# A change to a kernel

A Trainium2 kernel in Tile for eight cores. Each change is traced through the code before it is run; then its result is given, and at the end why.

## The inputs

From the reference program:

~~~python
D_MODEL = 1024
BATCH = 1
SEQ = 1024
DEPTH = 1
MIX_WIDTH = D_MODEL
GDN_WIDTH = MIX_WIDTH // 2
GDN_HEAD_DIM = 64
GDN_HEADS = GDN_WIDTH // GDN_HEAD_DIM
GDN_CHUNK = 64
CONV_K = 5
SGU_WIDTH = MIX_WIDTH - GDN_WIDTH
SGU_GROUPS = 4
SGU_GROUP_DIM = SGU_WIDTH // SGU_GROUPS
SGU_CHUNK = 128
FF_DIM = 4 * D_MODEL
EPS = 1e-6
SPLIT_SIZES = (GDN_WIDTH, GDN_WIDTH, GDN_WIDTH, GDN_WIDTH,
               GDN_HEADS, GDN_HEADS, GDN_HEADS, GDN_HEADS,
               SGU_WIDTH, SGU_WIDTH)
SPLIT_POINTS = tuple(int(s) for s in np.cumsum(SPLIT_SIZES)[:-1])
IN_COLS = sum(SPLIT_SIZES)
kernel_name = "hybrid_gdn_sgu_encoder_block"
_first_inputs = setup_float32
_narrow_inputs = setup_float32
~~~

The reference program's inputs, by name, type and shape, before any split over the cores:

~~~text
x: bfloat16 [1, 1024, 1024]
norm_mix: bfloat16 [1, 1024]
w_in: bfloat16 [1, 1024, 3104]
conv_w: bfloat16 [1, 5, 1536]
a_log_fwd: bfloat16 [1, 8]
dt_bias_fwd: bfloat16 [1, 8]
a_log_bwd: bfloat16 [1, 8]
dt_bias_bwd: bfloat16 [1, 8]
gdn_norm: bfloat16 [1, 64]
sgu_v_norm: bfloat16 [1, 4, 128]
sgu_w: bfloat16 [1, 4, 128, 128]
sgu_b: bfloat16 [1, 4, 128]
sgu_out_norm: bfloat16 [1, 4, 128]
w_out: bfloat16 [1, 1024, 1024]
norm_ffn: bfloat16 [1, 1024]
w_ff1: bfloat16 [1, 1024, 4096]
w_ff2: bfloat16 [1, 4096, 1024]
norm_final: bfloat16 [1024]
~~~

## The kernel

This version passes the check below.

~~~python
from contextlib import ExitStack
import numpy as np
import ml_dtypes
from concourse import bass, mybir
AF = mybir.ActivationFunctionType
ALU = mybir.AluOpType
AX = mybir.AxisListType
BF = mybir.dt.bfloat16
F32 = mybir.dt.float32
EPS = 1e-6
LEVELS = (1, 2, 4, 8, 16, 32)
def input_shard_spec():
    head = (None, ("core_a", "core_b", "hbm"))
    return {
        "a_log_fwd": head,
        "a_log_bwd": head,
        "dt_bias_fwd": head,
        "dt_bias_bwd": head,
    }
def _consts():
    i = np.arange(128)
    same = (i[:, None] // 64) == (i[None, :] // 64)
    gt = i[:, None] > i[None, :]
    lt = i[:, None] < i[None, :]
    eq = i[:, None] == i[None, :]
    pm = (i % 64)[:, None]
    c = np.arange(64)[None, :]
    parts = {
        "ls0": same & gt,
        "ls1": same & lt,
        "ui0": same & (lt | eq),
        "ui1": same & (gt | eq),
        "ones_bd": same,
        "uc0": pm <= c,
        "uc1": pm >= c,
        "mb0": np.where(c >= pm, 0.0, -1000.0),
        "mb1": np.where(c <= pm, 0.0, -1000.0),
        "i64": pm == c,
        "fold64": i[:, None] % 64 == i[None, :] % 64,
        "fold32": i[:, None] % 32 == i[None, :] % 32,
    }
    for d in range(2):
        parts["nt%d" % d] = -1.0 * ((pm // 2 == c // 2) & (c % 2 == 1 - d) & (pm % 2 == d))
    for b in LEVELS[1:]:
        for d in range(2):
            cc = np.array([x for x in range(64) if (x // b) % 2 == d])[None, :]
            parts["nm%d_%d" % (b, d)] = -1.0 * ((pm // (2 * b) == cc // (2 * b)) & ((pm // b) % 2 == 1 - d))
    off, cols, at = {}, [], 0
    for k, v in parts.items():
        v = np.asarray(v, dtype=np.float32)
        off[k] = (at, v.shape[1])
        cols.append(v)
        at += v.shape[1]
    early = [eq, i[:, None] == (i[None, :] + 64) % 128, (i[:, None] // 64) == np.arange(2)[None, :]]
    early = np.concatenate([np.asarray(v, dtype=np.float32) for v in early], axis=1)
    return np.concatenate(cols, axis=1).astype(ml_dtypes.bfloat16), off, early.astype(ml_dtypes.bfloat16)
def kernel(tc, ins, outs):
    nc = tc.nc
    carr, coff, iarr = _consts()
    cdram = nc.inline_tensor(carr, name="kconsts")
    idram = nc.inline_tensor(iarr, name="kident")
    x = ins["x"][0]
    w_in = ins["w_in"][0].rearrange("(k p) c -> p k c", p=128)
    ET = mybir.EngineType
    with ExitStack() as es:
        pool = es.enter_context(tc.sbuf_pool(name="sb", bufs=1))
        pp = es.enter_context(tc.psum_pool(name="ps", bufs=8))
        rpool = es.enter_context(tc.sbuf_pool(name="rot", bufs=2))
        wpool = es.enter_context(tc.sbuf_pool(name="wpool", bufs=11))
        es.enter_context(tc.manual_schedule(engines={ET.PE, ET.Activation, ET.DVE, ET.SP}))
        OFF = {"ot0": "ts0", "ot1": "ts1", "ot2": "xs1", "f64": "E4_0", "f32": "E4_1", "hrb": "E2_0", "y1": "E2_1", "osq": "th0", "sj": "rb", "svr": "th1", "svg": "dr1", "WQ": "cdiag", "QQ": "xdiag", "PT": "wgs", "mixT": "th2", "vnr": "dr0", "gn": "xs0", "gated": "junk", "junk2": "junk", "hT": "act", "ffT": "u1", "wg": "u1", "xp": "u2", "x2": "u2", "x2b": "tok", "x2l": "xoT", "junk3": "sq", "rh": "xsum", "uw": "uw2"}
        def S(name, shape, dt=BF):
            return pool.tile(shape, dt, name=name, tag=OFF.get(name, name))
        def R(name, shape, dt=BF):
            return rpool.tile(shape, dt, name=name, tag={"rl": "xsq", "rh": "xsum"}.get(name, name))
        def PS(shape, dt=F32, name="ps"):
            return pp.tile(shape, dt, name=name, tag="ps")
        def W(name, shape):
            return wpool.tile(shape, BF, name=name, tag="w")
        V, A, G, T = nc.vector, nc.scalar, nc.gpsimd, nc.tensor
        mm = T.matmul
        wg = S("wg", [128, 8, 256])
        wgate_all = S("wgate_all", [128, 8, 32])
        xT_ = [W("xT%d" % h, [128, 4, 1024]) for h in range(2)]
        def xT(k):
            return xT_[k // 4][:, k % 4, :]
        cst = S("cst", [128, carr.shape[1]])
        ident_t = S("ident", [128, 258])
        ident, swap, oneblk = ident_t[:, 0:128], ident_t[:, 128:256], ident_t[:, 256:258]
        nmr = S("nmr", [8, 128])
        rows = S("rows", [16, 128])
        cwr = S("cwr", [5, 3, 64])
        par = S("par", [128, 4])
        gdn_bc = S("gdn_bc", [128, 64])
        vg_bc = S("vg_bc", [128, 512])
        nfin = [S("nfin64", [128, 512]), S("nfin32", [128, 256])]
        xo = S("xo", [128, 1024])
        sgw = S("sgw", [128, 4, 128])
        w_sv = W("w_sv", [128, 8, 512])
        w_su = W("w_su", [128, 8, 512])
        w_out = [W("wout%d" % h, [128, 4, 1024]) for h in range(2)]
        w1 = [W("w1_%d" % f, [128, 8, 512]) for f in range(8)]
        def C(key):
            a, n = coff[key]
            return cst[:, a:a + n]
        i64 = C("i64")
        for k in range(8):
            nc.sync.dma_start_transpose(out=xT(k), in_=x[:, k * 128:(k + 1) * 128])
        pid_a = nc.scalar.partition_id()
        pid_g = nc.gpsimd.partition_id()
        w_head = w_in[:, :, 0:2048].rearrange("p k (j c) -> p k j c", j=4)[:, :, :, bass.ds(pid_a * 64, 64)]
        for k in range(8):
            nc.scalar.dma_start(out=wg[:, k, :].rearrange("p (j c) -> p j c", j=4), in_=w_head[:, k])
            if k == 0:
                nc.scalar.dma_start(out=nmr[:], in_=ins["norm_mix"][0].rearrange("(k p) -> k p", p=128))
                nc.scalar.dma_start(out=ident_t[:], in_=idram[:, :])
        A.preload_act_table_set("natural_log_exp_and_others")
        zz = S("zz", [128, 512])
        mhalf = S("mhalf", [128, 16], F32)
        G.memset(mhalf[:, 0:8], -0.5)
        G.memset(mhalf[:, 8:16], 0.5)
        V.memset(zz[:], 0.0)
        cw = ins["conv_w"][0]
        G.dma_start(out=cwr[:], in_=cw.rearrange("t (j c) -> t j c", j=3)[:, :, bass.ds(pid_g * 64, 64)])
        G.dma_start(out=wgate_all[:], in_=w_in[:, :, 2048:2080])
        for j, nm in enumerate(("a_log_fwd", "a_log_bwd", "dt_bias_fwd", "dt_bias_bwd")):
            G.dma_start(out=par[:, j:j + 1], in_=ins[nm][0:1, 0:1].to_broadcast([128, 1]))
        pid_s = nc.sync.partition_id()
        nc.sync.dma_start(out=cst[:], in_=cdram[:, :])
        nc.sync.dma_start(out=w_sv[:], in_=w_in[:, :, 2592:3104])
        nc.sync.dma_start(out=w_su[:], in_=w_in[:, :, 2080:2592])
        nc.sync.dma_start(out=xo[:], in_=x[bass.ds(pid_s * 128, 128), :])
        nc.sync.dma_start(out=rows[0:8, :], in_=ins["norm_ffn"][0].rearrange("(k p) -> k p", p=128))
        nc.sync.dma_start(out=rows[8:12, :], in_=ins["sgu_out_norm"][0])
        nc.sync.dma_start(out=rows[12:16, :], in_=ins["sgu_b"][0])
        nc.sync.dma_start(out=sgw[:], in_=ins["sgu_w"][0].rearrange("g t s -> t g s"))
        nc.sync.dma_start(out=gdn_bc[:], in_=ins["gdn_norm"][0:1, :].to_broadcast([128, 64]))
        nc.sync.dma_start(out=vg_bc[:], in_=ins["sgu_v_norm"][0:1].rearrange("a g c -> a (g c)").to_broadcast([128, 512]))
        for h in range(2):
            nc.sync.dma_start(out=w_out[h][:], in_=ins["w_out"][0].rearrange("(k p) c -> p k c", p=128)[:, 4 * h:4 * h + 4, :])
        for f in range(8):
            nc.sync.dma_start(out=w1[f][:], in_=ins["w_ff1"][0].rearrange("(k p) c -> p k c", p=128)[:, :, f * 512:(f + 1) * 512])
            if f == 3:
                for n in range(2):
                    nc.sync.dma_start(out=nfin[0][n * 64:n * 64 + 64, :], in_=ins["norm_final"][n * 512:n * 512 + 512].unsqueeze(0).to_broadcast([64, 512]))
                for n in range(4):
                    nc.sync.dma_start(out=nfin[1][n * 32:n * 32 + 32, :], in_=ins["norm_final"][n * 256:n * 256 + 256].unsqueeze(0).to_broadcast([32, 256]))
        def bc8(ap, n=64):
            return ap.unsqueeze(1).to_broadcast([128, 8, n])
        def sc64(ap):
            return ap.unsqueeze(2).to_broadcast([128, 8, 64])
        epsb = S("epsb", [128, 1], F32)
        ones1 = S("ones1", [128, 1])
        onesm = S("onesm", [128, 128])
        V.memset(epsb[:], EPS)
        V.memset(ones1[:], 1.0)
        V.memset(onesm[:], 1.0)
        def warm(ps, n):
            for _ in range(n):
                mm(ps[:], lhsT=zz[:, 0:128], rhs=zz[:], start=True, stop=True)
        wps = PS([128, 512], name="warm")
        warm(wps, 6)
        nps = PS([128, 8], name="nps")
        nT = S("nT", [128, 8], F32)
        mm(nps[:], lhsT=nmr[:], rhs=ident[0:8, 0:8], start=True, stop=True)
        V.tensor_copy(nT[:], nps[:])
        warm(wps, 1)
        wgs = S("wgs", [128, 8, 256])
        wgate = S("wgate", [128, 8, 4])
        wgate2 = S("wgate2", [128, 8, 4])
        sgn = S("sgn", [128, 4])
        G.tensor_copy(wgate[:], wgate_all[:].rearrange("p k (g h) -> p k g h", h=8)[:, :, :, bass.ds(pid_g, 1)].rearrange("p k g h -> p k (g h)"))
        V.memset(sgn[:, 0:2], -1.0)
        V.memset(sgn[:, 2:4], 1.0)
        Q_, K_, V_, Z_ = range(4)
        ss_b = PS([128, 8], name="ss")
        gt_b = PS([128, 8, 4], name="gt")
        pj = [PS([128, 512], name="pj%d" % j) for j in range(4)]
        rT = S("rT", [128, 16], F32)
        cwT = S("cwT", [128, 3, 5], F32)
        cdiag = S("cdiag", [128, 3, 5, 128])
        xdiag = S("xdiag", [128, 3, 5, 128])
        xoT = S("xoT", [128, 8, 128])
        swT = S("swT", [128, 4, 128])
        xr = S("xr", [128, 1], F32)
        ea = S("ea", [128, 2], F32)
        junk = S("junk", [128, 1024])
        mm(ss_b[:], lhsT=zz[:, 0:128], rhs=zz[:, 0:8], start=True, stop=False)
        mm(gt_b[:].rearrange("p a b -> p (a b)"), lhsT=zz[:, 0:128], rhs=zz[:, 0:32], start=True, stop=False)
        def gates(k):
            for t in range(8):
                mm(gt_b[:, t, :], lhsT=xT(k)[:, t * 128:(t + 1) * 128], rhs=wgate2[:, k, :], start=False, stop=False, skip_group_check=True)
        def scale_w(k):
            V.tensor_scalar(wgs[:, k, :], wg[:, k, :], nT[:, k:k + 1], None, op0=ALU.mult)
        def sumsq_x(xsum):
            for t in range(8):
                mm(ss_b[:, t:t + 1], lhsT=xsum[:, t * 128:(t + 1) * 128], rhs=ones1[:], start=False, stop=False, skip_group_check=True)
        scale_w(0)
        cps = PS([128, 3, 5], name="cps")
        for k in range(8):
            xsq = R("xsq", [128, 1024])
            V.tensor_mul(xsq[:], xT(k), xT(k))
            if k < 7:
                scale_w(k + 1)
            if k % 4:
                xs = R("xsum", [128, 1024])
                V.tensor_add(xs[:], xsum[:], xsq[:])
                xsum = xs
            else:
                xsum = xsq
            if k == 3:
                xsum0 = xsum
                V.tensor_scalar(cwT[:], cps[:], 0.5, None, op0=ALU.mult)
                V.tensor_mul(wgate2[:], wgate[:], sgn[:].unsqueeze(1).to_broadcast([128, 8, 4]))
                V.tensor_mul(wgate2[:], wgate2[:], nT[:].unsqueeze(2).to_broadcast([128, 8, 4]))
            for j in (K_, V_, Q_, Z_):
                for h in range(2):
                    mm(pj[j][h * 64:h * 64 + 64, :], lhsT=wgs[:, k, j * 64:(j + 1) * 64], rhs=xT(k)[:, h * 512:(h + 1) * 512], start=(k == 0), stop=(k == 7))
            if k == 2:
                for j in range(3):
                    for h in (0, 64):
                        mm(cps[h:h + 64, j, :], lhsT=cwr[:, j, :], rhs=ident[0:5, 0:5], start=True, stop=True)
            if k == 4:
                sumsq_x(xsum0)
            if k == 7:
                sumsq_x(xsum)
                mm(ss_b[:], lhsT=zz[:, 0:128], rhs=zz[:, 0:8], start=False, stop=True)
            for kk in {4: (0, 1, 2), 5: (3, 4), 6: (5,), 7: (6, 7)}.get(k, ()):
                gates(kk)
        def scaled(eng, out, in_, f):
            if eng is A:
                A.mul(out, in_, f)
            else:
                eng.tensor_scalar(out, in_, f, None, op0=ALU.mult)
        def tap_mats(eng, j):
            for t in range(5):
                scaled(eng, cdiag[:, j, t, :], ident, cwT[:, j, t:t + 1])
            for t, lo in ((4, 0), (3, 0), (0, 64), (1, 64)):
                scaled(eng, xdiag[:, j, t, lo:lo + 64], swap[:, lo:lo + 64], cwT[:, j, t:t + 1])
        tap_mats(A, K_)
        tap_mats(A, V_)
        for h in range(2):
            G.tensor_mul(xoT[:, 4 * h:4 * h + 4, :], xT_[h][:, :, bass.ds(pid_g * 128, 128)], nT[:, 4 * h:4 * h + 4].unsqueeze(2).to_broadcast([128, 4, 128]))
        mm(gt_b[:].rearrange("p a b -> p (a b)"), lhsT=zz[:, 0:128], rhs=zz[:, 0:32], start=False, stop=True)
        lnx = S("lnx", [128, 8], F32)
        rstd = S("rstd", [128, 8], F32)
        rstb = S("rstb", [128, 8])
        A.activation(ea[:], par[:, 0:2], AF.Exp)
        A.activation(lnx[:], ss_b[:], AF.Ln, bias=epsb[:], scale=1.0 / 1024)
        A.activation(rstb[:], lnx[:], AF.Exp, scale=-0.5)
        A.activation(rstd[:], lnx[:], AF.Exp, scale=-0.5)
        G.tensor_copy(xr[:], rstd[:, bass.ds(pid_g, 1)])
        svp = PS([128, 512], name="svp")
        def sv_proj(ks):
            for k in ks:
                mm(svp[:], lhsT=xoT[:, k, :], rhs=w_sv[:, k, :], start=(k == 0), stop=(k == 7))
        sv_proj(range(0, 1))
        rb = S("rb", [128, 512])
        rbp = PS([128, 512], name="rbp")
        for t in range(4):
            for h in range(2):
                mm(rbp[h * 64:h * 64 + 64, t * 128:(t + 1) * 128], lhsT=rstb[:, h * 4 + t:h * 4 + t + 1].to_broadcast([128, 64]), rhs=ident, start=True, stop=True)
        A.copy(rb[:], rbp[:])
        sv_proj(range(1, 6))
        gy = S("gy", [128, 8, 4], F32)
        ga = S("ga", [128, 8, 4], F32)
        V.tensor_mul(gy[:], gt_b[:], rstd[:].unsqueeze(2).to_broadcast([128, 8, 4]))
        V.tensor_add(gy[:, :, 2:4], gy[:, :, 2:4], par[:, 2:4].unsqueeze(1).to_broadcast([128, 8, 2]))
        A.activation(ga[:], gy[:], AF.Abs)
        A.activation(ga[:], ga[:], AF.Exp, scale=-1.0)
        A.activation(ga[:], ga[:], AF.Ln, bias=1.0)
        A.preload_act_table_set("exp_and_others")
        xp = S("xp", [128, 4, 516])
        G.memset(xp[:, :, 0:2], 0.0)
        G.memset(xp[:, :, 514:516], 0.0)
        def xpm(j, scale=rb):
            V.tensor_mul(xp[:, j, 2:514], pj[j][:], scale[:])
        xpm(K_)
        sp = S("sp", [128, 8, 4], F32)
        V.scalar_tensor_tensor(sp[:], gy[:], 0.0, ga[:], op0=ALU.max, op1=ALU.add)
        gf = S("gf", [128, 4, 8], F32)
        ghi = S("ghi", [128, 4, 8])
        glo = S("glo", [128, 4, 8])
        for d in range(2):
            V.tensor_scalar(gf[:, d, :], sp[:, :, 2 + d], ea[:, d:d + 1], -1.0, op0=ALU.mult, op1=ALU.mult)
        V.tensor_scalar(gf[:, 2:4, :], sp[:, :, 0:2].rearrange("p t d -> p d t"), -1.0, None, op0=ALU.mult)
        V.tensor_copy(ghi[:], gf[:])
        V.tensor_sub(glo[:], gf[:], ghi[:])
        dr = [S("dr%d" % d, [128, 8, 64]) for d in range(2)]
        V.tensor_mul(dr[0][:], bc8(C("uc0")), sc64(ghi[:, 0, :]))
        V.tensor_mul(dr[1][:], bc8(C("uc1")), sc64(ghi[:, 1, :]))
        tap_mats(G, Q_)
        act = S("act", [128, 4, 512])
        th = [S("th%d" % j, [128, 512], F32) for j in range(4)]
        cps2 = {}
        def conv(j, taps=range(5)):
            if 0 in taps:
                cps2[j] = PS([128, 512], name="cp%d" % j)
            cp = cps2[j]
            for t in taps:
                mm(cp[:], lhsT=cdiag[:, j, t, :], rhs=xp[:, j, t:t + 512], start=(t == 0), stop=(t == 4))
            if 4 in taps:
                for (t, n) in ((4, 2), (3, 1)):
                    mm(cp[0:64, 512 - n:512], lhsT=xdiag[:, j, t, 0:64], rhs=xp[:, j, 2:2 + n], start=False, stop=True, skip_group_check=True)
                for (t, n) in ((0, 2), (1, 1)):
                    mm(cp[64:128, 0:n], lhsT=xdiag[:, j, t, 64:128], rhs=xp[:, j, 514 - n:514], start=False, stop=True, skip_group_check=True)
                tanh(j, cp)
        def tanh(j, cp):
            A.activation(th[j][:], cp[:], AF.Tanh)
        def silu(j, cp):
            V.scalar_tensor_tensor(act[:, j, :], th[j][:], 1.0, cp[:], op0=ALU.add, op1=ALU.mult)
        ssn = {}
        def sumsq(j):
            ssn[j] = PS([128, 4, 2], name="ssn")
            for t in range(4):
                mm(ssn[j][:, t, :], lhsT=sq[:, j, t * 128:(t + 1) * 128], rhs=oneblk, start=True, stop=True)
        def ss8(j):
            return ssn[j][:].rearrange("p t h -> p h t")
        def v8(ap):
            return ap.rearrange("p (h t) -> p h t", h=2)
        def gram(src):
            dst = [PS([128, 4, 64], name="gram") for _ in range(2)]
            for t in range(4):
                for (h, r) in ((0, 0), (1, 64), (0, 64), (1, 0)):
                    c0 = t * 128 + r
                    mm(dst[h][r:r + 64, t, :], lhsT=act[h * 64:h * 64 + 64, K_, c0:c0 + 64], rhs=act[h * 64:h * 64 + 64, src, c0:c0 + 64], start=True, stop=True)
            return dst
        conv(K_)
        silu(K_, cps2[K_])
        sq = S("sq", [128, 2, 512])
        V.tensor_mul(sq[:, K_], act[:, K_], act[:, K_])
        xpm(V_)
        ecum = S("ecum", [128, 2, 3, 8], F32)
        gam = S("gam", [128, 2, 8, 64])
        beta = S("beta", [128, 2, 8], F32)
        dps = []
        for d in range(2):
            dp = PS([128, 8, 64], name="dp%d" % d)
            mm(dp[:], lhsT=ident, rhs=bc8(C("mb%d" % d)), start=True, stop=False)
            mm(dp[:], lhsT=ident, rhs=sc64(ghi[:, 2 + d, :]), start=False, stop=False)
            mm(dp[:], lhsT=ident, rhs=sc64(glo[:, 2 + d, :]), start=False, stop=False)
            mm(dp[:], lhsT=C("ls%d" % d), rhs=dr[d][:], start=False, stop=True)
            if d == 0:
                sv_proj(range(6, 7))
                gg = gram(K_)
                sv_proj(range(7, 8))
                sumsq(K_)
            A.activation(gam[:, d], dp[:], AF.Exp)
        cum = PS([128, 2, 3, 8], name="cum")
        for d in range(2):
            for n, key in enumerate(("ui%d" % d, "ls%d" % d, "ones_bd")):
                mm(cum[:, d, n, :], lhsT=C(key), rhs=ghi[:, d, :], start=True, stop=False)
                mm(cum[:, d, n, :], lhsT=C(key), rhs=glo[:, d, :], start=False, stop=True)
        A.activation(ecum[:], cum[:], AF.Exp)
        A.activation(beta[:], gf[:, 2:4, :], AF.Exp)
        svr = S("svr", [128, 512], F32)
        A.copy(svr[:], svp[:])
        A.preload_act_table_set("gelu_and_others")
        su = S("su", [128, 4, 128])
        sv = S("sv", [128, 4, 128])
        vss = S("vss", [128, 2, 4], F32)
        vr = S("vr", [128, 2, 4], F32)
        sj = S("sj", [128, 4, 128])
        svg = S("svg", [128, 4, 128])
        vnr = S("vnr", [128, 4, 128])
        gated = S("gated", [128, 4, 128], F32)
        def group_sq(src, n):
            for g in range(4):
                A.activation(sj[:, g, :], src[:, g, :], AF.Square, scale=float(128 ** -0.5), accum_out=vss[:, n, g:g + 1])
        A.activation(sv[:].rearrange("p a b -> p (a b)"), svr[:], AF.Gelu, scale=xr[:])
        rk = S("rk", [128, 8], F32)
        ske = S("ske", [128, 8], F32)
        V.tensor_scalar(v8(ske[:]), ss8(K_), EPS, None, op0=ALU.add)
        V.reciprocal(rk[:], ske[:])
        kn = S("kn", [128, 8], F32)
        G1 = S("G1", [128, 8, 64])
        for h in range(2):
            V.tensor_mul(G1[:, 4 * h:4 * h + 4], gg[h][:], rk[:, 4 * h:4 * h + 4].unsqueeze(2).to_broadcast([128, 4, 64]))
        MT = S("MT", [128, 2, 8, 64])
        for d in range(2):
            V.tensor_mul(MT[:, d], gam[:, d], G1[:])
        lam = S("lam", [128, 2, 8], F32)
        V.tensor_mul(lam[:], beta[:], rk[:].unsqueeze(1).to_broadcast([128, 2, 8]))
        xpm(Q_)
        tok = S("tok", [128, 4, 8, 64])
        def totok(eng, j):
            tp = PS([128, 4, 128], BF, name="tp")
            for t in range(4):
                T.transpose(tp[:, t, :], act[:, j, t * 128:(t + 1) * 128], ident)
            src = tp[:].rearrange("p t (h c) -> p t h c", h=2)
            dst = tok[:, j].rearrange("p (h t) c -> p t h c", h=2)
            (eng.tensor_copy if eng is V else eng.copy)(dst, src)
        quads = [(p, r) for p in range(8) for r in (0, 64)]
        Xs = [S("xs%d" % d, [128, 8, 64]) for d in range(2)]
        Ts = [S("ts%d" % d, [128, 8, 64]) for d in range(2)]
        E = {}
        for d in range(2):
            G.tensor_copy(Xs[d][:], bc8(i64))
            G.tensor_copy(Ts[d][:], bc8(i64))
        for b in LEVELS[1:]:
            for d in range(2):
                E[b, d] = S("E%d_%d" % (b, d), [128, 8, 64])
                G.memset(E[b, d][:], 0.0)
        kqs = S("kqs", [128, 8, 64])
        q_tok, z_tok, k_tok, v_tok = tok[:, Q_], tok[:, Z_], tok[:, K_], tok[:, V_]
        XP = [PS([128, 8, 64], name="XP%d" % d) for d in range(2)]
        TP = [PS([128, 8, 64], name="TP%d" % d) for d in range(2)]
        for d in range(2):
            mm(XP[d][:], lhsT=ident, rhs=bc8(i64), start=True, stop=True)
            mm(TP[d][:], lhsT=ident, rhs=bc8(i64), start=True, stop=True)
        def do_silu(j):
            silu(j, cps2[j])
        def do_z1():
            A.activation(th[Z_][:], xp[:, Z_, 2:514], AF.Tanh, scale=0.5)
        def do_z2():
            V.scalar_tensor_tensor(act[:, Z_], th[Z_][:], 1.0, xp[:, Z_, 2:514], op0=ALU.add, op1=ALU.mult)
        def group_rstd(n):
            G.tensor_scalar(vr[:, n, :], vss[:, n, :], EPS, None, op0=ALU.add)
            G.tensor_tensor(vr[:, n, :], vr[:, n, :], mhalf[:, 0:4], op=ALU.pow)
        def do_sv():
            group_sq(sv, 0)
            group_rstd(0)
            G.tensor_mul(svg[:].rearrange("p a b -> p (a b)"), sv[:].rearrange("p a b -> p (a b)"), vg_bc[:])
            G.tensor_mul(vnr[:], svg[:], vr[:, 0, :].unsqueeze(2).to_broadcast([128, 4, 128]))
        def do_su():
            A.activation(su[:].rearrange("p a b -> p (a b)"), sup[0][:], AF.Gelu, scale=xr[:])
        def do_swt():
            tps = PS([128, 4, 128], BF, name="tps")
            for g in range(4):
                T.transpose(tps[:, g, :], sgw[:, g, :], ident)
            V.tensor_copy(swT[:], tps[:])
        def gram_q():
            kq = gram(Q_)
            for h in range(2):
                V.tensor_mul(kqs[:, 4 * h:4 * h + 4], kq[h][:], rk[:, 4 * h:4 * h + 4].unsqueeze(2).to_broadcast([128, 4, 64]))
        vk = S("vk", [128, 8, 3, 64])
        kg, vn = [vk[:, :, 0], vk[:, :, 2]], vk[:, :, 1]
        nec = S("nec", [128, 2, 8], F32)
        dl = S("dl", [128, 2, 8], F32)
        kd = [S("kd%d" % d, [128, 8, 64]) for d in range(2)]
        dq = [S("dq%d" % d, [128, 8, 64]) for d in range(2)]
        dg = [S("dg%d" % d, [128, 8, 64]) for d in range(2)]
        atT = S("atT", [128, 2, 8, 64])
        zg = S("zg", [128, 8, 64])
        G.tensor_scalar(nec[:], ecum[:, :, 0, :], -1.0, None, op0=ALU.mult)
        G.tensor_mul(dl[:], ecum[:, :, 1, :], lam[:])
        G.tensor_tensor(kn[:], ske[:], mhalf[:, 8:16], op=ALU.pow)
        G.tensor_scalar(gdn_bc[:], gdn_bc[:], 4.0, None, op0=ALU.mult)
        for d in range(2):
            G.tensor_mul(dg[d][:], bc8(i64), sc64(ecum[:, d, 2, :]))
            G.tensor_mul(dq[d][:], bc8(i64), sc64(ecum[:, d, 0, :]))
        def operands1():
            for d in range(2):
                G.tensor_mul(kg[d], k_tok, sc64(nec[:, d, :]))
            for d in range(2):
                G.tensor_mul(kd[d][:], k_tok, sc64(dl[:, d, :]))
        def do_mixed():
            sup.append(PS([128, 4, 128], name="mp"))
            mp = sup[1]
            mm(mp[:], lhsT=rows[:], rhs=ident[0:16, 12:16].unsqueeze(2).to_broadcast([16, 4, 128]), start=True, stop=False)
            for g in range(4):
                mm(mp[:, g, :], lhsT=swT[:, g, :], rhs=vnr[:, g, :], start=False, stop=(g == 3))
        def do_gated(h):
            V.tensor_mul(gated[:, 2 * h:2 * h + 2], sup[1][:, 2 * h:2 * h + 2], su[:, 2 * h:2 * h + 2])
        opl = []
        def idle(n):
            if not opl:
                opl.append(PS([128, 8, 64], name="op"))
            for _ in range(n):
                mm(opl[0][:].rearrange("p a b -> p (a b)"), lhsT=zz[:, 0:128], rhs=zz[:], start=True, stop=True)
        def do_vn():
            V.tensor_mul(vn, v_tok, sc64(kn[:]))
        def operands2():
            for d in range(2):
                G.tensor_mul(atT[:, d], gam[:, d], kqs[:])
            G.tensor_mul(sq[:, Q_], act[:, Q_], act[:, Q_])
            G.tensor_mul(zg[:], z_tok, bc8(gdn_bc[:]))
        def half(ap, b, which):
            return ap.rearrange("p (g two b) -> p g two b", two=2, b=b)[:, :, which, :]
        def half8(ap, b, which):
            return ap.rearrange("p t (g two b) -> p (t g) two b", two=2, b=b)[:, :, which, :]
        def sgu_proj(dst, w, ks):
            for k in ks:
                mm(dst[:], lhsT=xoT[:, k, :], rhs=w[:, k, :], start=(k == 0), stop=(k == 7))
        E1T = [S("E1T%d" % d, [128, 8, 64]) for d in range(2)]
        def level1():
            b = 1
            for d in range(2):
                V.tensor_mul(E1T[d][:], MT[:, d], bc8(C("nt%d" % d)))
            for d in range(2):
                for (p, r) in quads:
                    mm(XP[d][r:r + 64, p, :], lhsT=E1T[d][r:r + 64, p, :], rhs=i64[r:r + 64, :], start=False, stop=True, skip_group_check=True)
                mm(TP[d][:], lhsT=ident, rhs=E1T[d][:], start=False, stop=True, skip_group_check=True)
                A.copy(half8(Xs[d][:], b, d), half8(XP[d][:], b, d))
                if d == 0:
                    A.copy(half8(Ts[d][:], b, 1 - d), half8(TP[d][:], b, 1 - d))
                else:
                    V.tensor_copy(half8(Ts[d][:], b, 1 - d), half8(TP[d][:], b, 1 - d))
                yield
        def level(b):
            last = b == LEVELS[-1]
            mx = []
            for d in range(2):
                ps = PS([128, 8, 32], name="mx%d" % d)
                for (p, r) in quads:
                    mm(ps[r:r + 64, p, :], lhsT=MT[r:r + 64, d, p, :], rhs=half(Xs[d][r:r + 64, p, :], b, d), start=True, stop=True)
                mx.append(ps)
            for d in range(2):
                V.tensor_mul(E[b, d][:].rearrange("p t (g two b) -> p t g two b", two=2, b=b)[:, :, :, d, :],
                             mx[d][:].rearrange("p t (g b) -> p t g b", b=b),
                             C("nm%d_%d" % (b, d)).rearrange("p (g b) -> p g b", b=b).unsqueeze(1).to_broadcast([128, 8, 32 // b, b]))
            yield
            for d in range(2):
                if not last:
                    for (p, r) in quads:
                        mm(half(XP[d][r:r + 64, p, :], b, d), lhsT=Ts[d][r:r + 64, p, :], rhs=half(E[b, d][r:r + 64, p, :], b, d), start=False, stop=True, skip_group_check=True)
                for (p, r) in quads:
                    mm(half(TP[d][r:r + 64, p, :], b, 1 - d), lhsT=E[b, d][r:r + 64, p, :], rhs=half(Ts[d][r:r + 64, p, :], b, 1 - d), start=False, stop=True, skip_group_check=True)
                if not last:
                    A.copy(half8(Xs[d][:], b, d), half8(XP[d][:], b, d))
                if d == 0:
                    A.copy(half8(Ts[d][:], b, 1 - d), half8(TP[d][:], b, 1 - d))
                else:
                    V.tensor_copy(half8(Ts[d][:], b, 1 - d), half8(TP[d][:], b, 1 - d))
            yield
        fill = {
            1: ([lambda: xpm(Z_), lambda: totok(V, K_), lambda: conv(V_, (0,))], [operands1, do_sv]),
            2: ([lambda: conv(V_, (1, 2))], [do_z1]),
            4: ([lambda: conv(V_, (3, 4)), do_z2], []),
            8: ([lambda: do_silu(V_), lambda: conv(Q_, (0, 1))], []),
            16: ([lambda: totok(A, V_), do_vn, lambda: conv(Q_, (2,))], []),
            32: ([lambda: conv(Q_, (3, 4))], [lambda: do_silu(Q_), lambda: totok(A, Z_), lambda: su_proj(0, 1)]),
        }
        sup = []
        def su_proj(a, b):
            if a == 0:
                sup.append(PS([128, 512], name="sup"))
            sgu_proj(sup[0], w_su, range(a, b))
        for b in LEVELS:
            g = level1() if b == 1 else level(b)
            for part in range(2):
                next(g)
                for fn in fill[b][part]:
                    fn()
        uw = S("uw", [128, 2, 8, 128])
        for d in range(2):
            for hh in range(2):
                ps = PS([128, 4, 128])
                for p4 in range(4):
                    p = hh * 4 + p4
                    for r in (0, 64):
                        mm(ps[r:r + 64, p4, :], lhsT=Ts[d][r:r + 64, p, :], rhs=vk[r:r + 64, p, d:d + 2, :].rearrange("p a b -> p (a b)"), start=True, stop=True)
                if hh == 0:
                    V.tensor_copy(uw[:, d, 0:4, :], ps[:])
                else:
                    A.copy(uw[:, d, 4:8, :], ps[:])
        gram_q()
        totok(A, Q_)
        su_proj(1, 2)
        operands2()
        gn = S("gn", [128, 4, 128])
        mixT = S("mixT", [128, 8, 128])
        rps = PS([128, 16], name="rps")
        mm(rps[:], lhsT=rows[:], rhs=ident[0:16, 0:16], start=True, stop=True)
        V.tensor_copy(rT[:], rps[:])
        def U(d, p, r):
            return uw[r:r + 64, d, p, 64 - 64 * d:128 - 64 * d]
        def NW(d, p, r):
            return uw[r:r + 64, d, p, 64 * d:64 * d + 64]
        PT = S("PT", [128, 2, 8, 64])
        PN = S("PN", [128, 8, 64])
        QQ = S("QQ", [128, 2, 8, 64])
        WQ = S("WQ", [128, 2, 8, 64])
        p1 = []
        for h in range(2):
            ps, r = PS([128, 8, 64], name="p1"), h * 64
            for d in range(2):
                mm(ps[d * 64:d * 64 + 64], lhsT=i64[r:r + 64, :], rhs=dg[d][r:r + 64], start=True, stop=True)
            for p in range(8):
                for d in range(2):
                    mm(ps[d * 64:d * 64 + 64, p, :], lhsT=NW(d, p, r), rhs=kd[d][r:r + 64, p, :], start=False, stop=True, skip_group_check=True)
            if h == 0:
                V.tensor_copy(PT[:, h], ps[:])
            else:
                A.copy(PT[:, h], ps[:])
        pn = PS([128, 8, 64], name="pn")
        for d in range(2):
            r = d * 64
            mm(pn[r:r + 64], lhsT=i64[r:r + 64, :], rhs=dg[d][r:r + 64], start=True, stop=True)
        for p in range(8):
            for d in range(2):
                r = d * 64
                mm(pn[r:r + 64, p, :], lhsT=kd[d][r:r + 64, p, :], rhs=NW(d, p, r), start=False, stop=True, skip_group_check=True)
        V.tensor_copy(PN[:], pn[:])
        for h in range(2):
            ps, r = PS([128, 8, 64], name="p2"), h * 64
            for p in range(8):
                for d in range(2):
                    mm(ps[d * 64:d * 64 + 64, p, :], lhsT=kd[d][r:r + 64, p, :], rhs=U(d, p, r), start=True, stop=True)
            if h == 0:
                A.copy(QQ[:, h], ps[:])
            else:
                V.tensor_copy(QQ[:, h], ps[:])
        p3 = [PS([128, 8, 64], name="p3") for _ in range(2)]
        def wq(h):
            r = h * 64
            for p in range(8):
                for d in range(2):
                    mm(p3[h][d * 64:d * 64 + 64, p, :], lhsT=q_tok[r:r + 64, p, :], rhs=dq[d][r:r + 64, p, :], start=True, stop=False)
                for d in range(2):
                    mm(p3[h][d * 64:d * 64 + 64, p, :], lhsT=NW(d, p, r), rhs=atT[r:r + 64, d, p, :], start=False, stop=True)
            A.copy(WQ[:, h], p3[h][:])
        P2 = S("P2", [128, 8, 64])
        Q2 = S("Q2", [128, 8, 64])
        do_swt()
        su_proj(2, 6)
        b1, b2 = PS([128, 8, 64], name="b1"), PS([128, 8, 64], name="b2")
        for p in range(8):
            for d in range(2):
                o, e = d * 64, 1 - d
                mm(b1[o:o + 64, p, :], lhsT=PN[o:o + 64, p, :], rhs=PT[o:o + 64, e, p, :], start=True, stop=True)
        for d in range(2):
            o, e = d * 64, 1 - d
            mm(b2[o:o + 64], lhsT=i64[o:o + 64, :], rhs=QQ[o:o + 64, e], start=True, stop=True)
        for p in range(8):
            for d in range(2):
                o, e = d * 64, 1 - d
                mm(b2[o:o + 64, p, :], lhsT=PT[o:o + 64, e, p, :], rhs=QQ[o:o + 64, d, p, :], start=False, stop=True, skip_group_check=True)
        A.copy(P2[:], b1[:])
        ST = S("ST", [128, 8, 64])
        G.memset(ST[0:64, 0, :], 0.0)
        G.memset(ST[64:128, 7, :], 0.0)
        cq = S("cq", [128, 8], F32)
        V.tensor_copy(ST[0:64, 1, :], b2[0:64, 0, :])
        V.tensor_copy(ST[64:128, 6, :], b2[64:128, 7, :])
        A.copy(Q2[:], b2[:])
        su_proj(6, 8)
        do_su()
        do_mixed()
        def scan(s):
            pf, pb = s, 7 - s
            ps = PS([128, 64], name="scan")
            mm(ps[0:64, :], lhsT=P2[0:64, pf, :], rhs=ST[0:64, pf, :], start=True, stop=True)
            mm(ps[64:128, :], lhsT=P2[64:128, pb, :], rhs=ST[64:128, pb, :], start=True, stop=True)
            V.tensor_add(ST[0:64, pf + 1, :], ps[0:64, :], Q2[0:64, pf, :])
            V.tensor_add(ST[64:128, pb - 1, :], ps[64:128, :], Q2[64:128, pb, :])
        xw = []
        def xw_part(a, b):
            for i in range(a, b):
                n, c = i // 5, i % 5
                if c == 0:
                    xw.append(PS([128, 512], name="xw"))
                if c == 4:
                    mm(xw[n][:], lhsT=ident, rhs=xo[:, n * 512:(n + 1) * 512], start=False, stop=False)
                else:
                    mm(xw[n][:], lhsT=mixT[:, 4 + c, :], rhs=w_out[1][:, c, n * 512:(n + 1) * 512], start=(c == 0), stop=False)
        def o_intra(ps_):
            for p in ps_:
                for d in range(2):
                    for r in (0, 64):
                        mm(op[r:r + 64, p, :], lhsT=atT[r:r + 64, d, p, :], rhs=U(d, p, r), start=False, stop=True, skip_group_check=True)
        idle(1)
        op = opl[0]
        scan(1)
        wq(0)
        scan(2)
        wq(1)
        do_gated(0)
        scan(3)
        o_intra(range(8))
        do_gated(1)
        group_sq(gated, 1)
        group_rstd(1)
        G.tensor_mul(gn[:], gated[:], vr[:, 1, :].unsqueeze(2).to_broadcast([128, 4, 128]))
        A.preload_act_table_set("natural_log_exp_and_others")
        scan(4)
        scan(5)
        for d in range(2):
            o, e = d * 64, 1 - d
            for p in range(8):
                mm(op[e * 64:e * 64 + 64, p, :], lhsT=WQ[o:o + 64, e, p, :], rhs=QQ[o:o + 64, d, p, :], start=False, stop=True, skip_group_check=True)
        w2p = PS([128, 8, 64], name="w2p")
        for p in range(8):
            for d in range(2):
                o, e = d * 64, 1 - d
                mm(w2p[o:o + 64, p, :], lhsT=PN[o:o + 64, p, :], rhs=WQ[o:o + 64, e, p, :], start=True, stop=True)
        A.copy(WQ[0:64, 1], w2p[0:64])
        A.copy(WQ[64:128, 0], w2p[64:128])
        scan(6)
        sumsq(Q_)
        V.tensor_scalar(v8(cq[:]), ss8(Q_), EPS, 4096 * EPS, op0=ALU.add, op1=ALU.mult)
        for p in range(8):
            for h in range(2):
                mm(op[h * 64:h * 64 + 64, p, :], lhsT=WQ[:, h, p, :], rhs=ST[:, p, :], start=False, stop=True, skip_group_check=True)
        tpg = PS([128, 4, 128], BF, name="tpg")
        for g in range(4):
            T.transpose(tpg[:, g, :], gn[:, g, :], ident)
        osq = S("osq", [128, 8, 64], F32)
        osb = S("osb", [128, 8, 64])
        sso = S("sso", [128, 8], F32)
        for h in range(2):
            A.activation(osq[:, 4 * h:4 * h + 4, :], op[:, 4 * h:4 * h + 4, :], AF.Square)
            V.tensor_reduce(sso[:, 4 * h:4 * h + 4], osq[:, 4 * h:4 * h + 4, :], axis=AX.X, op=ALU.add)
        ms = S("ms", [128, 8], F32)
        fl = S("fl", [128, 8])
        y1 = S("y1", [128, 8, 64])
        y = S("y", [128, 8, 64])
        V.tensor_add(ms[:], cq[:], sso[:])
        for g in range(3):
            A.mul(mixT[:, 4 + g, :], tpg[:, g, :], rT[:, 8 + g:9 + g])
        A.activation(ms[:], ms[:], AF.Ln)
        A.activation(fl[:], ms[:], AF.Exp, scale=-0.5)
        A.mul(mixT[:, 7, :], tpg[:, 3, :], rT[:, 11:12])
        xw_part(0, 10)
        V.tensor_mul(y1[:], op[:], zg[:])
        V.tensor_mul(y[:], y1[:], sc64(fl[:]))
        yt = S("yt", [128, 8, 64])
        with tc.collective(replica_groups=[list(range(8))], shared_outs=[yt[:]], sems=1) as cc:
            (recv,) = cc.sems
            inc = cc.remote_dma_broadcast_einops(yt[:], y[:], remote_sem=recv, rearrange="R p S f -> S p R f")
            cc.wait_inc(recv, inc, acquire=[yt[:]])
        w2 = [W("w2_%d" % f, [128, 4, 1024]) for f in range(8)]
        tpy = PS([128, 4, 128], BF, name="tpy")
        for c in range(4):
            T.transpose(tpy[:, c, :], yt[:, 2 * c:2 * c + 2, :].rearrange("p a b -> p (a b)"), ident)
        V.tensor_copy(mixT[:, 0:4, :], tpy[:])
        for f in range(8):
            G.tensor_copy(w2[f][0:1, 0, 0:1], yt[0:1, 0, 0:1])
            nc.sync.dma_start(out=w2[f][:], in_=ins["w_ff2"][0].rearrange("(k p) c -> p k c", p=128)[:, 4 * f:4 * f + 4, :])
            if f == 0:
                x2b = S("x2b", [128, 1024])
                x2l = S("x2l", [128, 1024])
                hT = S("hT", [128, 8, 128])
                tph = [PS([128, 2, 128], BF, name="tph") for _ in range(4)]
                for n in range(2):
                    for c in range(4):
                        mm(xw[n][:], lhsT=mixT[:, c, :], rhs=w_out[0][:, c, n * 512:(n + 1) * 512], start=False, stop=(c == 3))
                V.tensor_copy(x2b[:, 0:512], xw[0][:])
                A.copy(x2b[:, 512:1024], xw[1][:])
                for t in range(4):
                    for k in range(2):
                        T.transpose(tph[t][:, k, :], x2b[:, (2 * t + k) * 128:(2 * t + k + 1) * 128], ident)
                    if t != 2:
                        V.tensor_mul(hT[:, 2 * t:2 * t + 2, :], tph[t][:], rT[:, 2 * t:2 * t + 2].unsqueeze(2).to_broadcast([128, 2, 128]))
                    else:
                        for k in range(2):
                            A.mul(hT[:, 2 * t + k, :], tph[t][:, k, :], rT[:, 2 * t + k:2 * t + k + 1])
        x2s = S("x2s", [128, 3], F32)
        junk2 = S("junk2", [128, 1024])
        hr = S("hr", [128, 1], F32)
        for n in range(2):
            A.activation(junk2[:, n * 512:(n + 1) * 512], xw[n][:], AF.Square, accum_out=x2s[:, n:n + 1])
            V.tensor_sub(x2l[:, n * 512:(n + 1) * 512], xw[n][:], x2b[:, n * 512:(n + 1) * 512])
        V.tensor_add(x2s[:, 2:3], x2s[:, 0:1], x2s[:, 1:2])
        A.activation(hr[:], x2s[:, 2:3], AF.Ln, scale=1.0 / 1024, bias=epsb[:])
        hrb16 = S("hrb16", [128, 2])
        hrb = S("hrb", [128, 128], F32)
        A.activation(hr[:], hr[:], AF.Exp, scale=-0.5)
        ffT = S("ffT", [128, 32, 128])
        rls = []
        def relu_sq(f4):
            rh = R("rh", [128, 4, 128])
            V.tensor_mul(rh[:], rls[f4][:], hrb[:].unsqueeze(1).to_broadcast([128, 4, 128]))
            V.tensor_mul(ffT[:, f4 * 4:f4 * 4 + 4, :], rh[:], rh[:])
        for f4 in range(8):
            ps = PS([128, 4, 128], name="ff1")
            for j in range(4):
                for k in range(8):
                    mm(ps[:, j, :], lhsT=w1[f4][:, k, j * 128:(j + 1) * 128], rhs=hT[:, k, :], start=(k == 0), stop=(k == 7))
            rl = R("rl", [128, 4, 128])
            rls.append(rl)
            A.activation(rl[:], ps[:], AF.Relu)
            if f4 == 1:
                V.tensor_copy(hrb16[:, 0:1], hr[:])
                V.tensor_sub(hrb16[:, 1:2], hr[:], hrb16[:, 0:1])
                hps = PS([128, 128], name="hps")
                for n in range(2):
                    mm(hps[:], lhsT=hrb16[:, n:n + 1].to_broadcast([128, 128]), rhs=ident, start=(n == 0), stop=(n == 1))
                V.tensor_copy(hrb[:], hps[:])
                relu_sq(0)
            if f4 >= 1:
                relu_sq(f4)
        groups = ((0, 64), (64, 32), (96, 32))
        obs = [W("oall", [128, 8, 512])[:]]
        ob2 = W("oal2", [128, 8, 512])
        obs += [ob2[:, :, 0:256], ob2[:, :, 256:512]]
        folds = {64: S("f64", [128, 128], F32), 32: S("f32", [128, 128], F32)}
        for m in folds:
            G.tensor_copy(folds[m][:], C("fold%d" % m))
        junk3 = S("junk3", [128, 512])
        with tc.collective(replica_groups=[list(range(8))], shared_outs=[obs[0], ob2[:]], sems=3) as cc:
            parts = []
            def finish(gi):
                t0, m = groups[gi]
                nb = 128 // m
                cw_ = 1024 // nb
                ys = parts[gi]
                gs = S("gs%d" % gi, [128, 1], F32)
                fr = S("fr%d" % gi, [128, 1], F32)
                ot = S("ot%d" % gi, [128, cw_])
                A.activation(junk3[:, 0:cw_], ys[:], AF.Square, accum_out=gs[:])
                fps = PS([128, 1], name="fold")
                mm(fps[:], lhsT=folds[m][:], rhs=gs[:], start=True, stop=True)
                A.activation(fr[:], fps[:], AF.Ln, scale=1.0 / 1024, bias=epsb[:])
                A.activation(fr[:], fr[:], AF.Exp, scale=-0.5)
                V.scalar_tensor_tensor(ot[:], ys[:], fr[:, 0:1], nfin[0 if m == 64 else 1][:], op0=ALU.mult, op1=ALU.mult)
                inc = cc.remote_dma_broadcast_einops(obs[gi], ot[:], remote_sem=cc.sems[gi], repeat="R p f -> S p R f")
                cc.wait_inc(cc.sems[gi], inc, acquire=[obs[gi]])
                for n in range(nb):
                    nc.sync.dma_start(out=outs[0][0].rearrange("(r p) d -> p r d", p=128)[t0:t0 + m, :, n * cw_:(n + 1) * cw_], in_=obs[gi][n * m:(n + 1) * m])
            for gi, (t0, m) in enumerate(groups):
                nb = 128 // m
                cw_ = 1024 // nb
                ys = PS([128, cw_], name="ys%d" % gi)
                for si, src in enumerate((x2b, x2l)):
                    for n in range(nb):
                        mm(ys[n * m:(n + 1) * m, :], lhsT=ident[:, t0:t0 + m], rhs=src[:, n * cw_:(n + 1) * cw_], start=(si == 0), stop=False)
                for f in range(32):
                    if f == 40 // nb and gi:
                        finish(gi - 1)
                    for n in range(nb):
                        mm(ys[n * m:(n + 1) * m, :], lhsT=ffT[:, f, t0:t0 + m], rhs=w2[f // 4][:, f % 4, n * cw_:(n + 1) * cw_], start=False, stop=(f == 31))
                parts.append(ys)
            finish(2)
~~~

## The check

Each version is built for the chip and then run in the instruction-level simulator with its race detector on. The run must end, and the outputs must be finite and agree with the reference within bounds. A version can fail by a data race, a semaphore race, a deadlock, NaN or inf, wrong values, a read of memory that it has not written, or a refusal by the build. The simulator fills memory that was never written with NaN and refuses most reads of bytes that still belong to an earlier tile. Tile gives a tile its slot at its first write; tiles of one tag take their slots in the order in which the code first writes them, while other ready work may be reordered; a deadlock over slots is found when the kernel is built.

## Change 1, to the kernel above

~~~diff
--- before.py
+++ after.py
@@ -379,6 +379,9 @@
         MT = S("MT", [128, 2, 8, 64])
         for d in range(2):
             V.tensor_mul(MT[:, d], gam[:, d], G1[:])
+        E1T = [S("E1T%d" % d, [128, 8, 64]) for d in range(2)]
+        for d in range(2):
+            V.tensor_mul(E1T[d][:], MT[:, d], bc8(C("nt%d" % d)))
         lam = S("lam", [128, 2, 8], F32)
         V.tensor_mul(lam[:], beta[:], rk[:].unsqueeze(1).to_broadcast([128, 2, 8]))
         xpm(Q_)
@@ -482,11 +485,8 @@
         def sgu_proj(dst, w, ks):
             for k in ks:
                 mm(dst[:], lhsT=xoT[:, k, :], rhs=w[:, k, :], start=(k == 0), stop=(k == 7))
-        E1T = [S("E1T%d" % d, [128, 8, 64]) for d in range(2)]
         def level1():
             b = 1
-            for d in range(2):
-                V.tensor_mul(E1T[d][:], MT[:, d], bc8(C("nt%d" % d)))
             for d in range(2):
                 for (p, r) in quads:
                     mm(XP[d][r:r + 64, p, :], lhsT=E1T[d][r:r + 64, p, :], rhs=i64[r:r + 64, :], start=False, stop=True, skip_group_check=True)
@@ -529,7 +529,7 @@
             4: ([lambda: conv(V_, (3, 4)), do_z2], []),
             8: ([lambda: do_silu(V_), lambda: conv(Q_, (0, 1))], []),
             16: ([lambda: totok(A, V_), do_vn, lambda: conv(Q_, (2,))], []),
-            32: ([lambda: conv(Q_, (3, 4))], [lambda: do_silu(Q_), lambda: totok(A, Z_), lambda: su_proj(0, 1)]),
+            32: ([lambda: conv(Q_, (3, 4))], [lambda: do_silu(Q_), lambda: totok(A, Z_), do_swt]),
         }
         sup = []
         def su_proj(a, b):
@@ -556,7 +556,7 @@
                     A.copy(uw[:, d, 4:8, :], ps[:])
         gram_q()
         totok(A, Q_)
-        su_proj(1, 2)
+        su_proj(0, 2)
         operands2()
         gn = S("gn", [128, 4, 128])
         mixT = S("mixT", [128, 8, 128])
@@ -612,8 +612,8 @@
             A.copy(WQ[:, h], p3[h][:])
         P2 = S("P2", [128, 8, 64])
         Q2 = S("Q2", [128, 8, 64])
-        do_swt()
-        su_proj(2, 6)
+        su_proj(2, 8)
+        do_su()
         b1, b2 = PS([128, 8, 64], name="b1"), PS([128, 8, 64], name="b2")
         for p in range(8):
             for d in range(2):
@@ -634,8 +634,6 @@
         V.tensor_copy(ST[0:64, 1, :], b2[0:64, 0, :])
         V.tensor_copy(ST[64:128, 6, :], b2[64:128, 7, :])
         A.copy(Q2[:], b2[:])
-        su_proj(6, 8)
-        do_su()
         do_mixed()
         def scan(s):
             pf, pb = s, 7 - s
@@ -667,25 +665,26 @@
         wq(1)
         do_gated(0)
         scan(3)
-        o_intra(range(8))
         do_gated(1)
+        o_intra(range(4))
+        for d in range(2):
+            o, e = d * 64, 1 - d
+            for p in range(8):
+                mm(op[e * 64:e * 64 + 64, p, :], lhsT=WQ[o:o + 64, e, p, :], rhs=QQ[o:o + 64, d, p, :], start=False, stop=True, skip_group_check=True)
+        scan(4)
+        w2p = PS([128, 8, 64], name="w2p")
+        for p in range(8):
+            for d in range(2):
+                o, e = d * 64, 1 - d
+                mm(w2p[o:o + 64, p, :], lhsT=PN[o:o + 64, p, :], rhs=WQ[o:o + 64, e, p, :], start=True, stop=True)
+        A.copy(WQ[0:64, 1], w2p[0:64])
+        A.copy(WQ[64:128, 0], w2p[64:128])
+        scan(5)
         group_sq(gated, 1)
         group_rstd(1)
         G.tensor_mul(gn[:], gated[:], vr[:, 1, :].unsqueeze(2).to_broadcast([128, 4, 128]))
         A.preload_act_table_set("natural_log_exp_and_others")
-        scan(4)
-        scan(5)
-        for d in range(2):
-            o, e = d * 64, 1 - d
-            for p in range(8):
-                mm(op[e * 64:e * 64 + 64, p, :], lhsT=WQ[o:o + 64, e, p, :], rhs=QQ[o:o + 64, d, p, :], start=False, stop=True, skip_group_check=True)
-        w2p = PS([128, 8, 64], name="w2p")
-        for p in range(8):
-            for d in range(2):
-                o, e = d * 64, 1 - d
-                mm(w2p[o:o + 64, p, :], lhsT=PN[o:o + 64, p, :], rhs=WQ[o:o + 64, e, p, :], start=True, stop=True)
-        A.copy(WQ[0:64, 1], w2p[0:64])
-        A.copy(WQ[64:128, 0], w2p[64:128])
+        o_intra(range(4, 8))
         scan(6)
         sumsq(Q_)
         V.tensor_scalar(v8(cq[:]), ss8(Q_), EPS, 4096 * EPS, op0=ALU.add, op1=ALU.mult)
~~~

### Trace

1. Hunks in order.
   - Hunk 1: creates `E1T0`/`E1T1` (SBUF, own tags) and runs their DVE multiplies right after `MT`.
   - Hunk 2: removes that creation and the multiplies from `level1`.
   - Hunk 3: in `fill[32][1]`, `su_proj(0, 1)` becomes `do_swt` (one PSUM tile `tps`, SBUF `swT`).
   - Hunk 4: `su_proj(1, 2)` becomes `su_proj(0, 2)`, so `sup[0]` is first written there.
   - Hunk 5: `do_swt(); su_proj(2, 6)` becomes `su_proj(2, 8); do_su()`.
   - Hunk 6: drops `su_proj(6, 8); do_su()` before `do_mixed()`.
   - Hunk 7: reorders `o_intra`, the WQ·QQ products into `op`, `w2p`, the `WQ` overwrites, scans 4 and 5, and the `gated` square, rstd and `gn` work.

2. E1T operands. Is everything written before `V.tensor_mul(E1T[d][:], MT[:, d], bc8(C("nt%d" % d)))`? `MT[:, d]` is written by the DVE loop directly above, for both d. `C("nt0")` and `C("nt1")` are 64-column slices of `cst`, loaded by an SP DMA early on. `bc8` is defined well above. All three operands are [128, 8, 64] bf16 in SBUF starting at partition 0, so the two inputs share a start quadrant. The DVE read-after-write on `MT` needs a semaphore, and Tile generates it from the tile access. The name `E1T` is in kernel scope, so the generator `level1` sees it.

3. E1T tags. Does `OFF` alias either one? No key or value in `OFF` names `E1T0` or `E1T1`; each has its own slot, and the readers are only the `level1` matmuls `lhsT=E1T[d][r:r + 64, p, :]` and `rhs=E1T[d][:]`. The multiplies need no PSUM slot and wait only on what `MT` waited on, plus `cst`. The DVE work behind them (`lam`, `xpm(Q_)`) is delayed, not made dependent on anything later.

4. `level1` after the removal. It still yields twice, once per d, so `next(g)` for part 0 and part 1 both succeed. At d=0 PE accumulates into `XP[0]` and `TP[0]`, already seeded by identity matmuls with `start=True`. Nothing else in it changed.

5. `do_swt` in `fill[32][1]`. Are its names bound? It is a function defined before `fill`, using `sgw` (SP DMA), `ident` and `swT`, all present. `tps` is bf16 like its transpose input. It does not index `sup`, which is an empty list at that moment, so no lookup fails.

6. `sup` indexing. `su_proj(0, 2)` has a == 0 and appends sup[0]; k=0 gives `start=True`, k=1 neither. `su_proj(2, 8)` runs k=2..7 with `stop` at k=7. So k = 0..7 each runs once. `do_mixed` later appends sup[1]; `do_gated` reads `sup[1]`, `do_su` reads `sup[0]`. Indices agree. Between k=1 and k=2 other groups run, but two live tiles never share a bank, so no foreign `start` clears the bits of `sup[0]`.

7. PSUM slots around level 32. Could eight banks run out? Live when `tps` is first written: TP0, TP1 until their copies to `Ts`, `cpQ` until `do_silu(Q_)`, mx0, mx1 until the `E` multiplies, and the Z `tp`. XP0/XP1 had their last access at level 16, because level 32 skips them. Counting all of them with `tps` gives seven. Releases come from DVE and ACT instructions queued before anything needing later PE work: the TP copies, then `do_silu(Q_)`, then `totok(A, Z_)` on ACT, then the `swT` copy. `sup` is no longer held through the four `uw` tiles and the two gram tiles, so pressure there falls by one after `tps` goes.

8. Slots from `su_proj(0, 2)` to the scans. `sup` is held across `rps`, the two `p1`, `pn` and the two `p2`: at most seven tiles even if none were released. Then `do_su` on ACT releases it; formerly it was held across `b1` and `b2` as well. `p3` is first written in `wq`, so it takes no slot before.

9. `do_su` on ACT earlier. Queue order is the p1 and p2 copies, `do_su`, then `A.copy(P2[:], b1[:])`. `do_su` waits for PE k=7, which PE issues before `b1`. PE's `b1` waits for `PN`, `PT`, `QQ`, whose copies precede `do_su` on ACT or are on DVE. No loop. The active set is still the gelu one: no preload lies between.

10. `do_mixed` needs `swT` (written in step 5), `rows`, and `vnr` (from `do_sv`, fill 1). All precede it.

11. Hunk 7, `WQ` lifetimes. The products into `op` read `WQ[o:o + 64, e]`: WQ[0:64, 1] for d=0 and WQ[64:128, 0] for d=1, in their original form. In the new text they come after `wq(0)` and `wq(1)`, before `A.copy(WQ[0:64, 1], w2p[0:64])` and `A.copy(WQ[64:128, 0], w2p[64:128])`. `w2p` also reads the originals before those copies. The write-after-read edges come from Tile's tracking. The final `lhsT=WQ[:, h, p, :]` products still follow both copies, after `scan(6)`.

12. Is every contribution added to `op` once? `o_intra(range(4))` gives p=0..3 and `o_intra(range(4, 8))` gives 4..7, both `start=False` after the zeroing `idle(1)`. Addition order changes only fp32 rounding. The second half lies before `scan(6)`, ahead of the `osq` read of `op`.

13. Cross-queue cycle in the scans. PE: scan(3), o_intra 0–3, products, scan(4), w2p, scan(5), o_intra 4–7, scan(6). DVE: scan 3 adds, `do_gated(1)`, scan 4 adds, scan 5 adds. `do_gated(1)` waits on `mp` and `su`, both issued before. ACT: WQ copies, w2p copies, then `group_sq(gated, 1)`. Each wait points backward in the text, so no cycle forms. Live banks peak at `mp`, `op`, two `p3` and scans, with `mp` freed by `do_gated(1)` ahead of the scan 4 adds.

14. The later `group_sq(gated, 1)`. Its Square still precedes the natural-log preload. `gn` (tag `xs0`, whose last reader is the level 32 `mx` matmuls) is still written before `T.transpose(tpg...)`. Pool work is ordered by Tile's semaphores.

15. Weighing. No step left a fault open. The riskiest new access is the `WQ` overwrite by `w2p`, now pulled ahead of scan 5; it is closed by the products and `w2p` matmuls standing above both `A.copy` lines. Next is the `tps` bank at level 32, closed by the count of seven. The forecast is that the version passes.

Verdict before the run: it passes the check (chance of passing: 93 in 100).

### Result

The version failed with a data race.

~~~text
concourse.bass_interp.WorkerRaceCondition: Worker process crashed during simulation: 1 (exit code 1), 2 (exit code 1), 3 (exit code 1), 4 (exit code 1), 5 (exit code 1), 6 (exit code 1), 7 (exit code 1), 8 (exit code 1)
Worker 1 raised bass_rust.PsumBankConflict: PSUM bank conflict (core 0): PE WRITE(op_1503) and the earlier PE WRITE(op_1503) both use PSUM bank 0, partitions 64-95, and nothing orders them: the earlier instruction is PE instruction #2040 and engine PE is only synchronized with PE instructions through #2004. PSUM collision: two Tensor Engine matmuls from different row tiles (stationary operands at SBUF partitions 64 and 0, tiling mode 64x64) write the same PSUM bank quadrant (partitions 64-127 and 64-127) without ordering. The PE array runs different row tiles of one tiling mode concurrently; o [cut]
Prior Instruction I-1603 :  PE Matmult out=[dt.float32@op_1503_set+32960:[[512, 64], [1, 64]]] in=[dt.bfloat16@uw_1263_set+132480:[[2048, 64], [1, 64]], dt.bfloat16@atT_665_set+66240:[[1024, 64], [1, 64]]] start_tensor_calc=False stop_tensor_calc=True tile_size=(64, 64) tile_position=(64, 64) ldweights=False  layer=timed_kernel
Current Instruction I-1604 :  PE Matmult out=[dt.float32@op_1503_set+32768:[[512, 64], [1, 64]]] in=[dt.bfloat16@QQ_1344_set:[[1024, 64], [1, 64]], dt.bfloat16@WQ_1345_set+512:[[1024, 64], [1, 64]]] start_tensor_calc=False stop_tensor_calc=True tile_size=(64, 64) tile_position=(0, 64) ldweights=False  layer=timed_kernel
Prior Instruction Traceback:
File "kernel.py", line 669, in kernel
o_intra(range(4))
File "kernel.py", line 659, in o_intra
mm(op[r:r + 64, p, :], lhsT=atT[r:r + 64, d, p, :], rhs=U(d, p, r), start=False, stop=True, skip_group_check=True)
~~~

## Trying a fix

The message names two TensorE writes to `op`: the prior one is the last matmul of `o_intra(range(4))` (`r = 64`, position (64, 64)), the current one the first product `WQ[0:64, 1]` by `QQ` (position (0, 64)). Different row tiles write one bank on partitions 64-127, so queue order is not enough. The product waits for `A.copy(WQ[:, h], p3[h][:])` of `wq(1)`, which likely accounts for #2004, but `o_intra(range(4))` stands after that. In the kernel before the change, `scan(5)` waited for the `scan(4)` adds, hence past `o_intra`; hunk 7 put the products directly behind `o_intra`. One repair is a wait covering it. Placed before `wq(1)`, the half is covered by that copy, and both the split and early products stay. The second half already stands behind `scan(5)`, whose operands wait past `scan(4)` and the products.

~~~diff
--- before.py
+++ after.py
@@ -663,9 +663,9 @@
         wq(0)
         scan(2)
+        o_intra(range(4))
         wq(1)
         do_gated(0)
         scan(3)
         do_gated(1)
-        o_intra(range(4))
         for d in range(2):
             o, e = d * 64, 1 - d
~~~

The first product must wait for the ACT copy of `p3[1]`, which waits for the last `wq(1)` matmul, now issued after `o_intra(range(4))`. The zeroing `idle(1)` is covered by the adds of `scan(1)` that `scan(2)` awaits. The moved half reads `atT` and `uw`, which `wq` reads too, and takes no new slot. The products and `o_intra(range(4, 8))` are separated by the `scan(4)` to `scan(5)` wait. A second hidden conflict is the remaining, smaller risk. Chance of passing: 90 in 100.

The patched version passed the check.

The run confirms that the moved half removes the reported conflict and that no second one shows; the patched version was not run on a chip. The patch cures the fault: the `p3[1]` copy now orders both writes. It gives up the place of `o_intra(range(4))` after `scan(3)` and `do_gated(1)`. The reading of #2004 as the end of `wq(1)` remains a guess.

## Why change 1 failed

The deciding rule is in the message and on the Trainium skill's PSUM page: different row tiles of one tiling mode must not write one bank quadrant at the same time, and software must order them. Before the change, `scan(4)` and `scan(5)` between the blocks supplied that order through the DVE adds.

A chip would be harmed (not run): the page measured error 1004 at four or more fp32 columns per matmul; these write 64.

The trace in hindsight. Step 12 went wrong: "Addition order changes only fp32 rounding." It assumed that queue order suffices between accumulating matmuls and never compared row tiles. Step 11 examined the same products for `WQ` lifetimes only, and step 13 listed "o_intra 0–3, products" as neighbours without checking their shared output. Step 15 is therefore false where it says "No step left a fault open", and its list of risky accesses leaves this pair out.

The slices show it: `atT[r:r + 64, ...]` into `op[r:r + 64, ...]` keeps row and column tile equal, while `WQ[o:o + 64, ...]` into `op[e * 64:e * 64 + 64, ...]` crosses them. The change left no wait in that gap that covers `o_intra(range(4))`; the second half, `o_intra(range(4, 8))`, still had both scans in front.

A small slip: step 9 makes `b1` wait for `QQ`; of the two, only `b2` reads it.

To carry over. When matmul blocks that write one PSUM bank are reordered, compare each write with every earlier one that no wait covers, not only with its neighbour, by the start partition of the stationary operand and the output quadrant; if row tiles of one tiling mode differ on one quadrant, find a wait or an explicit drain that covers the earlier write.
